# Transformer block: normalised input, two kinds of attention heads, MLP, final norm

A Trainium2 kernel in Tile, and a series of changes to it. Each change is traced through the code, then its result is given.

The kernel keeps fp32 accuracy by splitting operands into F32R high and low parts and issuing three matmuls per product in `mm3`. It transposes and scales `x`, computes the first values directly, and computes most of the other value columns in two groups of seven products over sums of quadrants; attention, output projection, MLP and final norm follow. In the value and attention stages a `Plan` collects jobs with planned times and `run` sorts them by time and then by insertion, so the planned time sets the order in which instructions are written. PE multiplies into PSUM, ACT and DVE make the parts and sums, and SP moves most of the data. Tracked reads, writes and slot releases order the engines along that written order.

## The inputs

The reference program's inputs, by name, type and shape:

~~~text
x: float32 [1, 512, 2048]
g_attn: float32 [1, 2048]
w_in: float32 [1, 2048, 6152]
b_f: float32 [1, 8]
g_out_sb: float32 [1, 1024]
g_out_fox: float32 [1, 1024]
w_out: float32 [1, 2048, 2048]
g_mlp: float32 [1, 2048]
w_up: float32 [1, 2048, 8192]
w_down: float32 [1, 8192, 2048]
g_final: float32 [2048]
~~~

## The kernel

This version passes the check below. Parts that the changes do not touch are left out, as marked.

~~~python
from contextlib import ExitStack
import concourse.bass as bass
import concourse.tile as tile
from concourse import mybir
from concourse._compat import with_exitstack
from concourse.masks import make_identity
F32 = mybir.dt.float32
F32R = mybir.dt.float32r
AF = mybir.ActivationFunctionType
ALU = mybir.AluOpType
PSUM = bass.MemoryType.PSUM
P = 128
NT = 512
TB = NT // P
D = 2048
KC = D // P
NH = 8
DFF = 4 * D
EPS = 1e-6
SCALE = P ** -0.5
NEG = -1.0e30
WSB = NH * P
O1 = 6 * WSB
NU = DFF // P // 2
NV = 3 * P
OFF_Q = [896, 1024, 512, 0]
OFF_T = [0, 512, 1024, 896]
@with_exitstack
def block_kernel(ctx, tc, x, g_attn, w_in, b_f, g_out_sb, g_out_fox, w_out, g_mlp, w_up, w_down, g_final, y):
# ... lines 30 to 34 left out
    cp = ctx.enter_context(tc.tile_pool(name="const", bufs=1))
    wp = ctx.enter_context(tc.tile_pool(name="w", bufs=3))
    gates = cp.tile([P, TB, NH], F32, name="gates")
    cp.tile([P, 64], F32, name="pad0")
    pad = ctx.enter_context(tc.tile_pool(name="pad", bufs=1, side="right"))
    pad.tile([P, 120], F32, name="pad2")
    dp = ctx.enter_context(tc.tile_pool(name="dp", bufs=1, space=bass.MemoryType.DRAM))
# ... lines 42 to 51 left out
    def hi_lo(n):
# ... lines 53 to 56 left out
        return [wp.tile([P, 2 * NT], F32R, tag=f"w{c}", name=f"w{c}")[:, :n] for c in "hl"]
    def mm3(out, sh, sl, mh, ml, first, last):
        pe.matmul(out, sh, mh, start=first, stop=False, skip_group_check=True)
        pe.matmul(out, sh, ml, start=False, stop=False, skip_group_check=True)
        return pe.matmul(out, sl, mh, start=False, stop=last, skip_group_check=True)
# ... lines 62 to 67 left out
    def row_rstd(ss, name):
        v = cp.tile([P, TB], F32, name=name + "v")
        dve.tensor_reduce(v, ss, axis=mybir.AxisListType.X, op=ALU.add)
        dve.tensor_scalar(v, v, 1.0 / D, EPS, op0=ALU.mult, op1=ALU.add)
        a = cp.tile([P, TB], F32, name=name + "a")
        b = cp.tile([P, TB], F32, name=name + "b")
        rsqrt(v, v, a, b)
        return v
    def u_tile(c):
        return tuple(up.tile([P, NT], F32R, tag=f"u{p}{c}", name=f"u{p}") for p in "hl")
    ident = cp.tile([P, P], F32, name="ident")
    make_identity(nc, ident)
    g_rows = cp.tile([KC, P], F32, name="g_rows")
    act.dma_start(g_rows, g_attn[0].rearrange("(h p) -> h p", p=P))
    act.preload_act_table_set("natural_log_exp_and_others")
    g_in = cp.tile([P, KC], F32, name="g_in")
    g_rest = cp.tile([P, KC + 2 * NH], F32, name="g_rest")
    g_up, g_sb, g_fx = g_rest[:, :KC], g_rest[:, KC:KC + NH], g_rest[:, KC + NH:]
    bf = cp.tile([P, NH], F32, name="bf")
    eps = cp.tile([P, 1], F32, name="eps")
    pool.memset(eps, EPS)
    cp.tile([P, 8], F32, name="pad1")
    sums = cp.tile([P, TB, 4], F32, name="ss1")
    ss1, last_sum, before_last = sums[:, :, :2], sums[:, 0, 2:3], sums[:, 1, 2:3]
    ss2 = cp.tile([P, TB, 4], F32, name="ss2")
    ss3 = cp.tile([P, TB, 4], F32, name="ss3")
    wsums = dp.tile([P, NH // 2, 4, 2, 2, NT], F32, name="wsums")
    vd = [dp.tile([P, TB, 2 * P], F32, name="vd0")] + [dp.tile([P, TB, 2 * NV], F32, name=f"vd{i}") for i in (1, 2)]
    ckd = dp.tile([NH, NT], F32, name="ckd")
    whigh = dp.tile([P, NH // 2, 2, NT], F32, name="whigh")
    wraws = [dp.tile([P, NH // 2, 2, 2, NT], F32, name=f"wraws{p}") for p in (1, 2)]
    A_ORDER = (1, 4, 5, 6, 2, 7, 3)
    ROOMS = [f"f{c}{p}" for c in "hl" for p in A_ORDER]
    EARLY = [ROOMS[i] for i in (0, 1, 2, 3, 12, 13, 6, 7)]
    form1 = ctx.enter_context(tc.tile_pool(name="form1", bufs=1, reuse_waits="tile"))
    h4 = [[form1.tile([P, 4, NT], F32R, tag=EARLY[2 * i + j], name=f"h{c}{i}") for j, c in enumerate("HL")] for i in range(KC // 4)]
# ... lines 104 to 108 left out
    def v_columns(h):
        return 2 * WSB + h * P if h < NH else o0 + 2 * WSB + (h - NH) * P
    class Plan:
        def __init__(self):
            self.jobs = []
        def at(self, t, f, *args):
            self.jobs.append((t, len(self.jobs), f, args))
        def run(self):
            for _, _, f, args in sorted(self.jobs, key=lambda j: j[:2]):
                f(*args)
    class Piece:
        def __init__(self, src, a, b):
            self.src, self.a, self.b = src, a, b
        def load(self):
            self.raw = wp.tile([P, self.a, self.b], F32, tag="wraw", name="wraw")
            sp.dma_start(self.raw, self.src)
        def source(self):
            return self.raw
        def cast(self):
            self.hi, self.lo = (w.rearrange("p (a b) -> p a b", a=self.a) for w in hi_lo(self.a * self.b))
            act.copy(self.hi, self.source())
        def low(self):
            lows[0] = dve.tensor_tensor(self.lo, self.source(), self.hi.bitcast(F32), op=ALU.subtract)
        def plan(self, plan, load, cast, low):
            plan.at(load, self.load)
            plan.at(cast, self.cast)
            plan.at(low, self.low)
            return self
    def q_piece(i, which, half):
        h = order[i]
        c0 = (o0 if h >= NH else 0) + h % NH * P + which * WSB
        return Piece(w_in[half * K8 * P:(half + 1) * K8 * P, c0:c0 + P].rearrange("(a p) c -> p a c", p=P), K8, P)
# ... lines 141 to 143 left out
    with ExitStack() as stage:
        vf = stage.enter_context(tc.tile_pool(name="vf", bufs=1, reuse_waits="tile"))
        vq = [stage.enter_context(tc.tile_pool(name="vq0", bufs=1, side="right", reuse_waits="tile"))]
        vps = [stage.enter_context(tc.tile_pool(name=f"v{c}", bufs=1, space=PSUM, reuse_waits="tile")) for c in "xyz"]
        trp = stage.enter_context(tc.tile_pool(name="tr0", bufs=2, space=PSUM, reuse_waits="tile"))
        HALVES = slice(0, 4), slice(4, 8)
        x1 = vf.tile([P, 2, K8, 2 * P], F32, tag="e0", name="x1")
        x11, x21 = x1[:, 0], x1[:, 1]
        x12, f5 = (vf.tile([P, K8, 2 * P], F32, tag=f"e{i}", name=name) for i, name in ((1, "x12"), (2, "f5")))
        def bank(c):
            return vps["xyz".index(c)].tile([P, 2, NT], F32, tag=c, name=f"v{c}")
        def vtile(i):
            return vq[min(i, 1)].tile([P, K8, NV], F32, tag=f"q{i}", name=f"q{i}")
        def stored(i):
            return vq[0].tile([P, 2, NV], F32, tag=f"s{i}", name=f"s{i}")
        vrows = w_in.rearrange("(s a p) c -> s p a c", s=2, p=P)
        xr_cm = tc.tile_pool(name="xr", bufs=1, side="right", reuse_waits="tile")
        xr = xr_cm.__enter__()
        xt = [xr.tile([P, 2, TB, NT], F32, name=f"x{c}") for c in "ab"]
        plan = Plan()
        def x_block(k):
            c = k // 4
            return xt[c % 2][:, c // 2]
        def load_x(k, n):
            i = k % 4
            sp.dma_start(x_block(k)[:, :, i * P:(i + n) * P], xq[:, :, k * P:(k + n) * P])
        def columns(out, v, n):
            ps = trp.tile([P, NT], F32, tag="tr", name="trg")
            pe.transpose(ps[:, :n], v, ident[:n, :n])
            dve.tensor_copy(out, ps[:, :n])
        turned = {}
        def turn_x(k):
            ps = turned[k] = trp.tile([P, NT], F32, tag="tr", name="tr")
            for t in range(TB):
                pe.transpose(ps[:, t * P:(t + 1) * P], x_block(k)[:, t, k % 4 * P:(k % 4 + 1) * P], ident)
        def x_high(k):
            act.mul(hH[k], turned[k], g_in[:, k:k + 1])
        def x_low(k):
            dve.scalar_tensor_tensor(hL[k], turned[k], g_in[:, k:k + 1], hH[k].bitcast(F32), op0=ALU.mult, op1=ALU.subtract)
        def x_more(k):
            act.mul(x1[:, :, k, :], turned[k].rearrange("p (s n) -> p s n", s=2), g_in[:, k:k + 1])
        def x_sum(k):
            g, a = g_in[:, k:k + 1], k - K8
            dve.scalar_tensor_tensor(f5[:, a, :], turned[k][:, 2 * P:], g, x21[:, a, :], op0=ALU.mult, op1=ALU.add)
            dve.tensor_scalar(x12[:, a, :], turned[k][:, :2 * P], g, None, op0=ALU.mult)
        def square_x(half, t):
            x_ = xt[half][:, :, t, :]
            act.activation(x_, x_, AF.Square, accum_out=ss1[:, t, half:half + 1])
        Y, Z = bank("y"), bank("z")
# ... lines 193 to 195 left out
        w_of = {}
        def first_values(j, piece, i, half):
            for t in (2 * half, 2 * half + 1):
                ts = slice(t * P, (t + 1) * P)
                mm3(first_ps[t][:, :m], hH[j][:, ts], hL[j][:, ts], piece.hi[:, i, :], piece.lo[:, i, :], j == 0, j == KC - 1)
# ... lines 201 to 203 left out
        LOADS = {0: 1, 1: 1, 2: 2, 4: 4}
# ... lines 205 to 246 left out
        TV = mm_at[KC - 1] + step - 0.2
        rows_ = xr.tile([KC + 2 * NH, P], F32, name="rows")
# ... lines 249 to 254 left out
        def take_rows():
            columns(g_rest, rows_, KC + 2 * NH)
            dve.tensor_scalar(g_rest[:, KC:], g_rest[:, KC:], -0.5 / P, None, op0=ALU.mult)
        plan.at(mm_at[3] - 0.8, load_rows)
        plan.at(TV + 0.6, take_rows)
        def sums_of_x(p, a):
            out, u, v = {7: (x21, x11, x21), 6: (x11, f5, x11)}[p]
            dve.tensor_tensor(out[:, a], u[:, a], v[:, a], op=ALU.subtract)
        plan.at(mm_at[5] - 0.7, sums_of_x, 7, HALVES[0])
        plan.at(mm_at[6] - 0.7, sums_of_x, 6, HALVES[0])
        plan.at(TV + 0.9, sums_of_x, 7, HALVES[1])
        for t in range(TB):
            plan.at(TV - 2.4 + (0, 1.8, 3.6, 5.6)[t], square_x, 1, t)
        S = {}
        first_v = [None]
        def copy_first(i, ps):
            if i == 0:
                first_v[0] = wp.tile([P, TB, 2 * P], F32, tag="wraw", name="v0")
# ... lines 273 to 276 left out
        plan.at(TV + 4.3, copy_first, 0, Y)
        plan.at(TV + 6.5, copy_first, 1, Z)
        class Product(Piece):
            def __init__(self, p, group, a, T, first):
                self.p, self.a0, self.T, self.group = p, a, T, group
                self.a, self.b, self.first = 2, NV, first
                self.names = {1: ("11",), 2: ("21",), 3: ("22",), 5: ("11", "12", "11"), 6: ("11", "22", "11"),
                              4: ("21", "21", "11"), 7: ("12", "22", "12")}[p]
            def source(self):
                return quads[self.group][self.names[0]][:, self.a0:self.a0 + 2]
            def sum(self):
                out, u, v = (quads[self.group][n][:, self.a0:self.a0 + 4] for n in self.names)
                dve.tensor_tensor(out, u, v, op=ALU.subtract)
# ... lines 290 to 304 left out
        def new_bank(T, c):
            T[0] = bank(c)
        TP = 8.45
        def product(p, group, T, t, new=None, leads=(6.4, 4.2, 2.6)):
            if new is not None:
                plan.at(t - 0.01, new_bank, T, new)
            for n, a in enumerate(range(0, K8, 2)):
                w = Product(p, group, a, T, new is not None)
                tm = t + TP / 4 * n
                if len(w.names) > 1 and a % 4 == 0:
                    plan.at(tm - leads[0], w.sum)
                if group == 1 and p == 2:
                    plan.at(t + (-3.3, -1.5, 0.3, 2.3)[n], w.cast)
                    plan.at(t + (-1.5, -0.3, 2.2, 4.0)[n], w.low)
                elif group == 1 and p == 1:
                    plan.at(t + (-3.35, -1.25, 0.85, 2.95)[n], w.cast)
                    plan.at(t + (-2.45, -0.15, 1.95, 4.15)[n], w.low)
                else:
                    plan.at(tm - leads[1], w.cast)
                    plan.at(tm - leads[2], w.low)
                plan.at(tm, w.multiply)
        PLACES = {5: (3, 4), 6: (5, 6), 7: (1, 2)}
        f3 = []
        def last_sum_of_x(a):
            f = wp.tile([P, 4, 2 * P], F32, tag="wraw", name="f3")
            dve.tensor_tensor(f, x12[:, a], x11[:, a], op=ALU.subtract)
            f3.append(f)
        def form_tiles(p):
            if p == 3:
                t_ = vf.tile([P, 2, K8, 2 * P], F32R, tag="e0", name="s3")
                S[p] = [t_[:, 0], t_[:, 1]]
            else:
                S[p] = [vf.tile([P, K8, 2 * P], F32R, tag=f"e{i}", name=f"s{p}") for i in PLACES[p]]
        def form_source(p, i):
            return f3[i] if p == 3 else {5: f5, 6: x11, 7: x21}[p][:, HALVES[i]]
        def form_high(p, i):
            if i == 0:
                form_tiles(p)
            act.copy(S[p][0][:, HALVES[i]], form_source(p, i))
        def form_low(p, i):
            dve.tensor_tensor(S[p][1][:, HALVES[i]], form_source(p, i), S[p][0][:, HALVES[i]].bitcast(F32), op=ALU.subtract)
        def make_left(p, high, low):
            for i in range(2):
                plan.at(TV + high[i], form_high, p, i)
                plan.at(TV + low[i], form_low, p, i)
        keep = {}
        def saved(name, tile_, T, t0):
            out = keep[name] = tile_()
            for i in range(2):
                act.mul(out[:, i, :], T[0][:, i, :NV], r1s[0][:, t0 + i:t0 + i + 1])
        def added(name, T, t0, group, j):
            out = keep[name]
            for i in range(2):
# ... lines 358 to 360 left out
        r1_ab = [cp.tile([P, TB], F32, name=f"r1{c}") for c in "vab"]
# ... lines 362 to 367 left out
        def take_r1():
# ... lines 369 to 372 left out
            r1s[0] = v
        plan.at(TV + 5.0, r1_begin)
        plan.at(TV + 7.5, take_r1)
        plan.at(TV + 2.5, sums_of_x, 6, HALVES[1])
        for i in range(2):
            plan.at(TV + (3.1, 25.9)[i], last_sum_of_x, HALVES[i])
        def third():
            return wp.tile([P, 2, NV], F32, tag="wraw", name="s2")
        def open_quads():
            xr_cm.__exit__(None, None, None)
            vq.append(stage.enter_context(tc.tile_pool(name="vq1", bufs=1, side="right", reuse_waits="tile")))
            for name, i in (("11", 1), ("12", 2), ("22", 3)):
                load_quadrant(1, name, i)
        plan.at(TV + 3.6, open_quads)
        for group in (1, 2):
            t = TV + 7 * TP * (group - 1)
            T = {c: [None] for c in "xyz"}
            X4 = [None]
            product(2, group, T["x"], t, "x", (6.9, 4.3, 2.4) if group == 2 else (0, 0, 0))
            plan.at(t + TP + (5.0 if group == 1 else 0.6), saved, "11", lambda: stored(0), T["x"], 0)
            product(1, group, T["y"], t + TP, "y")
            plan.at(t + 2 * TP + (4.6 if group == 1 else 0.6), added, "11", T["y"], 0, group, 0)
            product(5, group, T["z"], t + 2 * TP, "z")
            plan.at(t + 3 * TP + 0.6, saved, "22", lambda: stored(1), T["z"], 2)
            product(6, group, T["y"], t + 3 * TP)
            plan.at(t + 4 * TP + 0.6, saved, "12", lambda: stored(0), T["y"], 0)
            product(4, group, X4, t + 4 * TP, "x")
            product(7, group, T["y"], t + 5 * TP)
            plan.at(t + 6 * TP + 0.5, added, "22", T["y"], 2, group, 1)
            plan.at(t + 6 * TP + 0.5, saved, "21", third, T["y"], 2)
            plan.at(t + 6 * TP + 1.9, added, "21", X4, 2, group, 0)
            product(3, group, T["z"], t + 6 * TP)
            plan.at(t + 7 * TP + 0.6, added, "12", T["z"], 0, group, 1)
            if group == 1:
                make_left(5, (8.0, 10.2), (9.2, 11.8))
                make_left(6, (12.5, 18.5), (16.2, 20.0))
                make_left(7, (28.4, 31.5), (30.0, 33.2))
                make_left(3, (40.0, 44.0), (42.2, 46.0))
                plan.at(t + 5 * TP - 1.0, load_quadrant, 2, "21", 0)
                plan.at(t + 5 * TP - 0.9, load_quadrant, 2, "11", 1)
                plan.at(t + 6 * TP - 1.0, load_quadrant, 2, "12", 2)
                plan.at(t + 7 * TP - 1.0, load_quadrant, 2, "22", 3)
        first_piece.plan(plan, TV + 13 * TP, TV + 14 * TP - 3.5, TV + 14 * TP - 1.5)
        plan.run()
    acc_cms = [tc.tile_pool(name=f"acc{c}", bufs=2, space=PSUM, reuse_waits="tile") for c in "ab"]
    accs = [cm.__enter__() for cm in acc_cms]
    acc_turn = [0]
    class acc:
        @staticmethod
        def tile(*args, **kwargs):
            acc_turn[0] += 1
            return accs[1 - acc_turn[0] % 2].tile(*args, **kwargs)
    mixp_cm = tc.tile_pool(name="mix", bufs=1, side="right", reuse_waits="tile")
    mixp = mixp_cm.__enter__()
    mixed = mixp.tile([P, 2 * NH, NT], F32, name="mixed")
    up_cm = tc.tile_pool(name="u", bufs=1, side="right", reuse_waits="tile")
    up = up_cm.__enter__()
    with tc.tile_pool(name="att", bufs=1, side="right", reuse_waits="tile") as at, \
            tc.tile_pool(name="attp", bufs=1, space=PSUM, reuse_waits="tile") as atp:
        def wide(name, dt=F32):
            return at.tile([P, 1280], dt, tag=name, name=name)
        wide("w"), wide("ph"), wide("pl", F32R)
        utri = at.tile([P, P], F32R, name="utri")
        onesr = at.tile([P, P], F32R, name="onesr")
        rb = at.tile([P, NT], F32, name="rb")
        cq = at.tile([P, TB, NH], F32, name="cq")
        lf = at.tile([P, TB, 2 * NH], F32R, name="lf")
        fe = at.tile([P, TB, NH], F32, name="fe")
# ... lines 441 to 443 left out
        tri = at.tile([P, P], F32, tag="uh5", name="tri")
        pool.memset(tri, 0.0)
        pool.affine_select(out=tri, in_=tri, compare_op=ALU.is_gt, fill=1.0, base=0, pattern=[[-1, P]], channel_multiplier=1)
        one = at.tile([P, P], F32, tag="ul5", name="one")
        pool.memset(one, 1.0)
        def widen_r1():
            w = now["rw"] = at.tile([P, NT], F32, tag="uh4", name="rw")
            for t in range(TB):
                dve.tensor_copy(w[:, t * P:(t + 1) * P], r1[:, t:t + 1].to_broadcast([P, P]))
        def turn_r1():
            now["rb"] = atp.tile([P, NT], F32, tag="o", name="trb")
            for t in range(TB):
                pe.transpose(now["rb"][:, t * P:(t + 1) * P], now["rw"][:, t * P:(t + 1) * P], ident)
# ... lines 457 to 467 left out
        def gates_3():
            cps = now["cps"] = atp.tile([P, TB, 2 * NH], F32, tag="o", name="cps")
# ... lines 470 to 473 left out
        def gates_4():
            act.copy(cq, now["cps"][:, :, :NH])
            dve.tensor_tensor(cq, cq, now["cps"][:, :, NH:], op=ALU.add)
        def gates_5():
            cT = now["cT"] = atp.tile([P, NT], F32, tag="o", name="cT")
            for t in range(TB):
                pe.transpose(cT[:NH, t * P:(t + 1) * P], cq[:, t, :], ident)
        def gates_6():
            ckT = at.tile([NH, NT], F32, tag="ul4", name="ckT")
            act.mul(ckT, now["cT"][:NH, :], -1.0)
            sp.dma_start(ckd, ckT)
        def project(i, which, piece, half, k0, k1):
            if half == 0 and k0 == 0:
                ps_of[i, which] = acc.tile([P, NT], F32, tag="acc", name="accq")
# ... lines 488 to 490 left out
        def scale_u(i, which):
            f = now["qf"] = at.tile([P, NT], F32, tag="uh4", name="qf")
# ... lines 493 to 497 left out
        def high_u(i, which):
            u_of[i, which] = u_tile(i % 2 * 2 + which)
            act.copy(u_of[i, which][0], now["qf"])
        def low_u(i, which):
            hi, lo = u_of[i, which]
            dve.tensor_tensor(lo, now["qf"], hi.bitcast(F32), op=ALU.subtract)
        def v_tiles():
            return tuple(at.tile([P, TB, 2 * P], F32R, tag=f"v{c}", name=f"v{c}", bufs=2) for c in "hl")
        def load_v(n):
            group, i = [(0, 0), (1, 0), (1, 1), (1, 2), (2, 0), (2, 1), (2, 2)][n]
            now["vr"] = at.tile([P, TB, 2 * P], F32, tag="vr", name="vr")
            sp.dma_start(now["vr"], vd[group][:, :, i * 2 * P:(i + 1) * 2 * P])
        def high_v(n):
            v_of[n] = v_tiles()
            if n == 0:
                for t in range(TB):
                    act.mul(v_of[n][0][:, t], now["vr"][:, t], r1[:, t:t + 1])
            else:
                act.copy(v_of[n][0], now["vr"])
        def low_v(n):
            vh, vl = v_of[n]
            if n == 0:
# ... lines 520 to 523 left out
        def rows(w):
            return [w[:, OFF_Q[i]:OFF_Q[i] + (i + 1) * P] for i in range(TB)]
# ... lines 526 to 529 left out
        class Head:
            def __init__(self, i):
                self.i, self.h = i, order[i]
            def scores(self):
                q, k = u_of[self.i, 0], u_of[self.i, 1]
                s = atp.tile([P, 1536], F32, tag="s", name="s")
# ... lines 536 to 542 left out
                def start():
                    self.w = wide("w")
                    act.activation(self.w, self.s, AF.Abs)
                def soft():
                    act.activation(self.w, self.w, AF.Exp, scale=-1.0)
                    act.activation(self.w, self.w, AF.Ln, bias=1.0)
                def maxed():
                    dve.scalar_tensor_tensor(self.w, self.s, 0.0, self.w, op0=ALU.max, op1=ALU.add)
                    causal(self.w, ALU.is_gt, 0.0)
# ... lines 552 to 555 left out
                def weights():
                    act.activation(self.w, self.w, AF.Exp)
                    causal(self.w, ALU.is_gt, 0.0)
                for dt, f in ((8.45, start), (9.75, soft), (12.4, maxed), (15.2, scan), (20.1, weights)):
                    plan.at(t + dt, f)
            def plan_fox(self, plan, t):
                h = self.h - NH
                def load():
                    self.cb = at.tile([P, NT], F32, tag="ul5", name="cb")
                    sp.dma_start(self.cb, ckd[h:h + 1, :].to_broadcast([P, NT]))
# ... lines 566 to 570 left out
                def maxed():
                    ml = at.tile([P, P], F32, tag="ml", name="ml")
# ... lines 573 to 576 left out
                def soft():
                    for i, r in enumerate(rows(self.w)):
                        act.activation(r, r, AF.Exp, bias=self.mx[:, i:i + 1], accum_out=self.l[:, i:i + 1])
# ... lines 580 to 585 left out
            def turn(self):
                w = self.w
                pt = self.pt = atp.tile([P, 1536], F32, tag="s", name="pt")
# ... lines 589 to 592 left out
            def p_high(self):
                if self.i < 2 * NH - 1:
                    self.ph, self.pl = wide("ph", F32R), wide("pl", F32R)
                else:
                    both = at.tile([P, 2, 1280], F32R, tag="ws", name="p_last")
                    self.ph, self.pl = both[:, 0], both[:, 1]
                act.copy(self.ph, self.pt[:, :1280])
            def p_low(self):
                dve.tensor_tensor(self.pl, self.pt[:, :1280], self.ph.bitcast(F32), op=ALU.subtract)
            def product(self):
                v, hs = v_of[self.i // 2], slice(self.i % 2 * P, (self.i % 2 + 1) * P)
                if self.i == 2 * NH - 1:
                    oq = atp.tile([P, 1536], F32, tag="s", name="oq")
                    self.o, self.q = oq[:, :NT], oq[:, NT:2 * NT]
                else:
                    self.o, self.q = atp.tile([P, NT], F32, tag="o", name="o"), None
                for j in range(TB):
                    n = NT - j * P
                    js = slice(OFF_T[j], OFF_T[j] + n)
                    last_heads[0] = mm3(self.o[:, j * P:], v[0][:, j, hs], v[1][:, j, hs], self.ph[:, js], self.pl[:, js], j == 0, j == TB - 1)
            def square(self):
                if self.i == 2 * NH - 1:
                    self.os, self.ra = (at.tile([P, NT], F32, name=f"{c}_last") for c in ("os", "ra"))
                else:
                    self.os = at.tile([P, NT], F32, tag="ul4", name="os")
                    self.ra = at.tile([P, NT], F32, tag="uh5", name="ra")
                if self.i == 2 * NH - 2:
                    n1 = at.tile([P, 2 * NT], F32, tag="vh", name="n1", bufs=2)
                    n2 = at.tile([P, 2 * NT], F32R, tag="vl", name="n2", bufs=2)
# ... lines 622 to 628 left out
            def square_low(self):
                dve.tensor_tensor(self.sl, self.sq, self.sh.bitcast(F32), op=ALU.subtract)
            def norm_sums(self):
                if self.q is None:
                    self.q = atp.tile([P, NT], F32, tag="o", name="ssq")
                pe.matmul(self.q, onesr, self.sh, start=True, stop=False)
                last_heads[1] = pe.matmul(self.q, onesr, self.sl, start=False, stop=True)
            def norm_1(self):
                act.activation(self.ra, self.q, AF.Ln, scale=1.0 / P, bias=eps)
                act.activation(self.ra, self.ra, AF.Exp, scale=-0.5)
# ... lines 639 to 645 left out
        class WeightSums:
            def __init__(self, m, ds, place):
                self.m, self.ds, self.place, self.n = m, ds, place, len(ds) * NT
            def load(self, sides=(0, 1)):
                if 0 in sides:
                    self.b = self.place()
# ... lines 652 to 655 left out
            def high(self, i):
                self.both = at.tile([P, 2, NT], F32R, tag="thi", name="tboth")
                act.copy(self.both[:, 0], self.q[(0, 2)[i]][:, :NT])
            def low(self, i):
                dve.tensor_tensor(self.both[:, 1], self.q[(0, 2)[i]][:, :NT], self.both[:, 0].bitcast(F32), op=ALU.subtract)
                sp.dma_start(wraws[i][:, self.m // 2, :, self.m % 2], self.both.bitcast(F32))
            def sum(self, i):
                out, u, v = ((0, 1, 0), (1, 3, 1), (3, 3, 0), (2, 2, 3))[i]
                dve.tensor_tensor(self.q[out], self.q[u], self.q[v], op=ALU.subtract)
            def high_6(self):
                self.hi = at.tile([P, 2, NT], F32R, tag="thi", name="thi")[:, 0]
                act.copy(self.hi, self.q[3][:, :NT])
            def low_6(self):
                t2 = self.q[3][:, :NT]
                dve.tensor_tensor(t2.bitcast(F32R), t2, self.hi.bitcast(F32), op=ALU.subtract)
                sp.dma_start(whigh[:, self.m // 2, self.m % 2], self.hi.bitcast(F32))
            def store(self, q0=0, q1=4):
                sp.dma_start(wsums[:, self.m // 2, q0:q1, self.ds[0]:self.ds[0] + len(self.ds), self.m % 2],
                             self.b[:, q0:q1].rearrange("p q (d c) -> p q d c", c=NT))
        def whole(m, t):
            w = WeightSums(m, (0, 1), lambda: mixed[:, :NH].rearrange("p (q a) n -> p q (a n)", a=2))
            for dt, f in ((-15.0 if m else 6.5, lambda: w.load((0,))), (2.7 if m else 6.6, lambda: w.load((1,))),
                          (21.5, lambda: w.high(0)), (22.3, lambda: w.low(0)), (TPER + 1.75, lambda: w.high(1)),
                          (TPER + 2.5, lambda: w.low(1)), (TPER + 3.3, lambda: w.sum(0)), (TPER + 6.7, lambda: w.sum(1)), (TPER + 6.8, lambda: w.store(0, 2)),
                          (TPER + 9.2, lambda: w.sum(2)), (TPER + 17.5, lambda: w.sum(3)),
                          (2 * TPER + 1.75, w.high_6), (2 * TPER + 2.5, w.low_6), (2 * TPER + 2.6, lambda: w.store(2, 4))):
                plan.at(t + dt, f)
        def half(m, d, n):
            t = TPER * n
            w = WeightSums(m, (d,), lambda: at.tile([P, 2, 1280], F32, tag="ws", name="ws")
                           .rearrange("p a b -> p (a b)")[:, :4 * NT].rearrange("p (q n) -> p q n", q=4))
            jobs = [(17.6 if n == 8 else 8.3, w.load)]
            if d == 0:
                c, a = (23.2, (1.75, 2.4, 3.1, 3.8, 5.6, 6.4)) if n > 7 else (16.4, (5.5, 6.3, 7.0, 9.0, 12.0, 17.4))
                jobs += [(c, lambda: w.high(0)), (c + 0.7, lambda: w.low(0)), (c + 1.2, lambda: w.sum(0)), (c + 2.0, lambda: w.sum(1))]
                jobs += [(TPER + dt, f) for dt, f in zip(a, (lambda: w.high(1), lambda: w.low(1), lambda: w.sum(2), lambda: w.sum(3), w.high_6, w.low_6))]
                jobs += [(TPER + a[-1] + 0.1, w.store)]
            else:
                at_ = (23.7, 24.4, 25.1, TPER + 2.4) if n > 8 else [TPER + dt for dt in (2.4, 3.1, 6.4, 7.1)]
                jobs += [(dt, lambda j=j: w.sum(j)) for j, dt in enumerate(at_)] + [(at_[-1] + 0.1, w.store)]
            for dt, f in jobs:
                plan.at(t + dt, f)
        def last_values(pieces, step, t):
            if step == 0 and t == 0:
                banks = [accs[1].tile([P, NT], F32, tag="acc", name="accv") for _ in range(2)]
                now["v"] = [banks[t_ // 2][:, t_ % 2 * 2 * P:(t_ % 2 + 1) * 2 * P] for t_ in range(TB)]
            ts = slice(t * P, (t + 1) * P)
            for i in range(4):
                k = 4 * step + i
                mm3(now["v"][t], hH[k][:, ts], hL[k][:, ts], pieces[step].hi[:, i, :], pieces[step].lo[:, i, :],
                    k == 0 and t % 2 == 0, k == KC - 1)
# ... lines 707 to 711 left out
        TRI, TPER = 0.681, 27.05
# ... lines 713 to 715 left out
        for n in range(2 * NH + 1):
# ... lines 717 to 755 left out
            if 0 <= i_s < 2 * NH:
                H = heads[i_s]
# ... lines 758 to 764 left out
                if i_s % 2 == 0 and i_s < 2 * NH - 2:
                    p_ = i_s // 2
                    plan.at(t - 12.0, load_v, p_)
                    plan.at(t + (5.4 if i_s >= NH else 16.5), high_v, p_)
                    plan.at(t + (6.3 if i_s >= NH else 23.65), low_v, p_)
            if 0 <= i_o < 2 * NH - 2:
                H = heads[i_o]
                plan.at(t + 0.68, H.product)
                plan.at(t + 2.7, H.square)
                plan.at(t + 4.6, H.square_low)
# ... lines 775 to 777 left out
        for i, dt in ((2 * NH - 2, 1.0), (2 * NH - 1, 3.0)):
            H = heads[i]
            plan.at(t_end + dt, H.product)
            plan.at(t_end + dt + 2.0, H.square)
            plan.at(t_end + dt + 3.7, H.square_low)
            plan.at(t_end + dt + 4.5, H.norm_sums)
            plan.at(t_end + dt + 5.0, H.norm_1)
            plan.at(t_end + dt + 6.3, H.norm_2)
        for dt, f in ((5.4, widen_r1), (6.0, turn_r1), (6.7, lambda: act.copy(rb, now["rb"])), (6.8, gates_1), (8.0, gates_2), (10.8, gates_3),
                      (12.0, gates_4), (13.4, gates_5), (14.0, gates_6)):
            plan.at(dt, f)
        for m in range(4):
            whole(m, TPER * 2 * m)
        for m in range(4, NH):
            half(m, 0, 2 * m - 1)
            half(m, 1, 2 * m)
# ... lines 794 to 798 left out
    form2 = ctx.enter_context(tc.tile_pool(name="form2", bufs=1, reuse_waits="tile"))
    class form:
        @staticmethod
        def tile(*args, tag, **kwargs):
            return (form1 if tag in EARLY else form2).tile(*args, tag=tag, **kwargs)
    G_ORDER = (1, 2, 6, 5, 7, 3, 4)
    G = {p: [form.tile([P, NH, 2 * P], F32R, tag=ROOMS[2 * i + c], name=f"g{p}") for c in range(2)]
         for i, p in enumerate(G_ORDER)}
    F = {p: [None, None] for p in A_ORDER}
    def f_parts(p, a):
        t_ = F[p][a // 2 % 2]
        return [t_[:, a // 4 * 2 + a % 2, c, :] for c in range(2)]
    def f_both(p, a):
        return F[p][a // 2 % 2][:, a // 4 * 2 + a % 2].rearrange("p c n -> p (c n)")
    PAIRS = (0, 1, 4, 5, 6, 7, 2, 3)
    sm = ctx.enter_context(tc.tile_pool(name="sm", bufs=2, reuse_waits="tile"))
    xp_cm = tc.tile_pool(name="xp", bufs=1, reuse_waits="tile")
    xp = xp_cm.__enter__()
    ops, turns = ExitStack(), ExitStack()
    trp = turns.enter_context(tc.tile_pool(name="tr1", bufs=2, space=PSUM, side="right", reuse_waits="tile"))
    xd = [dp.tile([P, TB, NT], F32, name=f"xd{n}") for n in range(4)]
# ... lines 820 to 831 left out
    def a_form(p, c, out, s=None):
        split(*out, a_source(p, c, s))
    class Unit:
        def __init__(self, u):
            self.u = u
            cols = slice(2 * u * P, 2 * (u + 1) * P)
            rows_ = w_up.rearrange("(a i p) f -> i p a f", i=2, p=P)
            self.rows = rows_[0][:, :, cols], rows_[1][:, :, cols]
            self.b = []
            if u >= 2:
                self.load(0)
                self.load(1)
            self.A = None
            self.both = u >= 2
        def load(self, i, a=slice(0, KC // 2)):
            if a.start == 0:
                self.raw = rw.tile([P, KC // 2, 2 * P], F32, tag="rw", name="wu")
# ... lines 849 to 861 left out
        def room(self, p):
            return [w.rearrange("p (a b) -> p a b", b=P) for w in hi_lo(2 * NT)]
# ... lines 864 to 868 left out
        def multiply(self, p, parts):
            hi, lo = parts
            if self.A is None:
                self.A, self.C, self.B = (ups.tile([P, NT], F32, tag=c, name=f"ps{c}") for c in "acb")
# ... lines 873 to 887 left out
            return ins
        def product(self, p):
            ins = self.multiply(p, self.parts(p))
            self.finish(p)
            return ins
        def copies(self, p):
            if p == 6:
                if self.u % 2 == 0:
                    hidden[0] = sg[0].tile([P, 2, 2, NT], F32, tag="c", name="c", bufs=2)
                self.pair = hidden[0]
                self.c = hidden[0][:, self.u % 2]
                self.m6 = sm.tile([P, 2 * P], F32, tag="m6", name="m6l")
            if p == 2:
                self.l = sg[0].tile([P, 2, NT], F32, tag="l", name="l")
# ... lines 902 to 922 left out
        def finish(self, p):
# ... lines 924 to 930 left out
            if p == 2:
                if self.u % 2 == 0:
                    hidden[0] = rw.tile([P, 2, 2, NT], F32, tag="rw", name="c")
# ... lines 934 to 936 left out
            if p in (1, 6, 7):
                self.m = sm.tile([P, 2 * P], F32, tag="m6" if p == 6 else "m", name=f"s{p}", bufs=2 if p == 6 else 1)
# ... lines 939 to 953 left out
    aps, bps, cps = (ops.enter_context(tc.tile_pool(name=f"{c}ps", bufs=1, space=PSUM, reuse_waits="tile")) for c in "abc")
    A, B, C = (q.tile([P, 2, NT], F32, name=f"acco{c}") for c, q in zip("abc", (aps, bps, cps)))
    A, B = (A, B), (B, A)
    S_OF = xp.tile([P, NH, 2 * P], F32, tag="hr1", name="s12")
    out_rows = w_out.rearrange("(m s p) c -> s p m c", s=2, p=P)
    def g_form(p, *parts):
        for m0, m1 in parts:
            a_form(p, mixed[:, 2 * m0:2 * m1].rearrange("p (m s) n -> p m s n", s=2), [g[:, m0:m1, :] for g in G[p]])
    def parts_at(pool_, tag):
        t_ = pool_.tile([P, 2, 2 * NT], F32R, tag=tag, name="wx")
        return [t_[:, 0], t_[:, 1]]
    px_cm = tc.tile_pool(name="px", bufs=1, reuse_waits="tile")
# ... lines 966 to 984 left out
    def out_weights(p, db, m0):
        raw = wp.tile([P, 2, NT], F32, tag="wraw", name="wo")
# ... lines 987 to 996 left out
    def begin(t, j, db):
        if t + j + db == 0:
            quarter[t, j] = wp.tile([P, 2, NT], F32, tag="wraw", name="x2")
        else:
            quarter[t, j] = xp.tile([P, 2, NT], F32, tag="x2", name="x2", bufs=3)
# ... lines 1002 to 1007 left out
    def turn_quarter(t0, j, db):
        n = 2 * j + db
        x_ = quarter[t0, j]
        if hr[db][j] is None:
            hr[db][j] = xp.tile([P, 2, 2, NT], F32, tag=f"hr{j}", name="hr")
        for a in range(2):
            tr = trp.tile([P, 2, 2 * P], F32, tag="tr", name="tr1")
# ... lines 1015 to 1023 left out
    def take_squares():
        t0, n, x_ = squares.pop(0)
        for t in range(2):
            act.activation(x_[:, t, :], x_[:, t, :], AF.Square, accum_out=ss2[:, 2 * t0 + t, n:n + 1])
    def left_form(p, db, j):
        if F[p][db] is None:
            F[p][db] = form.tile([P, 4, 2, 2 * P], F32R, tag=f"f{'hl'[db]}{p}", name=f"f{p}")
        a_form(p, hr[db][j], [F[p][db][:, 2 * j:2 * j + 2, c, :] for c in range(2)])
    pending = []
    for db in range(2):
# ... lines 1034 to 1057 left out
        for i, p in enumerate(G_ORDER):
# ... lines 1059 to 1073 left out
            if db == 0 and p == 5:
# ... lines 1075 to 1077 left out
                rw = ctx.enter_context(tc.tile_pool(name="rw", bufs=5, side="right", reuse_waits="tile"))
# ... lines 1079 to 1108 left out
    ups_cm = tc.tile_pool(name="ups", bufs=2, space=PSUM, reuse_waits="tile")
    ups = ups_cm.__enter__()
    GROUPS = [(0, 3), (3, 3)] + [(u, 4) for u in range(6, NU - 2, 4)]
    ufd, at_unit = {}, {}
    for u0, n in GROUPS:
        ufd[u0, n] = {p: dp.tile([P, 2, n, 2 * P], F32, name=f"ufd{p}_{u0}") for p in range(1, 8)}
        for j in range(n):
            at_unit[u0 + j] = (u0, n), j
    usd = [dp.tile([P, 2, 2, NT], F32, name=f"usd{u}") for u in range(2)]
    def form_steps(p, c, u):
        src = a_source(p, c)
        yield
        st = wp.tile([P, 2, 2, 2 * P], F32R, tag="wraw", name="st")
# ... lines 1122 to 1130 left out
    def last_steps(u, h):
        yield
        st = wp.tile([P, 2, NT], F32R, tag="wraw", name="su")
# ... lines 1134 to 1137 left out
    ORDER = (1, 5, 2, 6, 3, 7, 4)
    UF_AT = dict(zip(ORDER, (1, 5, 6, 2, 7, 4, 3)))
    SUM_AT = dict(zip(ORDER[1:], (1, 5, 6, 2, 7, 4)))
    QUADS = [[2, 3], [4, 7]]
    M, uf = {}, {}
    def x2(t, n):
        return M[QUADS[t // 2][n // 2]][:, t % 2, n % 2, :]
    def load_uf(p, group):
        uf[p] = form.tile([P, 2, group[1], 2 * P], F32R, tag=f"fh{UF_AT[p]}", name=f"uf{p}")
        sp.dma_start(uf[p].bitcast(F32), ufd[group][p])
    def load_b(group, db):
# ... lines 1149 to 1151 left out
        for s in range(2):
            for j in range(2):
                t_ = rw.tile([P, n, NT], F32, tag="rw", name="wd")
# ... lines 1155 to 1176 left out
    def down_take(p, db, ps, first):
        if first:
            if p not in M:
                M[p] = form.tile([P, 2, 2, NT], F32, tag=f"fl{SUM_AT[p]}", name=f"m{p}")
# ... lines 1181 to 1183 left out
    def down_room(m):
        return [w.rearrange("p (a b) -> p a b", a=m) for w in hi_lo(m * NT)]
    def second(p, b, db, n):
        src = down_source(p, b, 0, n)
        ps = M1[db] if p == 1 else dps.tile([P, 2, NT], F32, tag="dps", name="accd")
# ... lines 1189 to 1195 left out
    def add_residual(p, db):
        t0, j = {2: (0, 0), 3: (0, 1), 4: (1, 0), 7: (1, 1)}[p]
        r = wp.tile([P, 2, NT], F32, tag="wraw", name="xr")
# ... lines 1199 to 1230 left out
    v2 = cp.tile([P, TB], F32, name="v2")
    dve.tensor_reduce(v2, ss2, axis=mybir.AxisListType.X, op=ALU.add)
    dve.tensor_scalar(v2, v2, 1.0 / D, EPS, op0=ALU.mult, op1=ALU.add)
    ev = cp.tile([P, TB], F32, name="ev")
    dve.scalar_tensor_tensor(ev, v2, EPS, v2, op0=ALU.mult, op1=ALU.mult)
    xp_cm.__exit__(None, None, None)
    hx = ctx.enter_context(tc.tile_pool(name="hx", bufs=1, reuse_waits="tile"))
    more_parts.append(lambda: parts_at(hx, "hx"))
    sg_cm = tc.tile_pool(name="sg", bufs=1, reuse_waits="tile")
    sg.append(sg_cm.__enter__())
    turns.close()
    mps_cm = tc.tile_pool(name="mps", bufs=1, space=PSUM, side="right", reuse_waits="tile")
    mps = mps_cm.__enter__()
    M1 = [mps.tile([P, 2, NT], F32, tag="m1", name="m1_0")]
    todo += [(q, hidden[0], 0) for q in A_ORDER]
    class FirstDown:
        def source(self, i):
            return b_first[0][:, 2 * i:min(2 * i + 2, GROUPS[0][1])]
        def room(self, i):
            m = min(2, GROUPS[0][1] - 2 * i)
            return [w.rearrange("p (a b) -> p a b", a=m) for w in hi_lo(m * NT)]
        def multiply(self, i, parts):
            multiply_down(M1[0], 1, 2 * i, *parts, i == 0, i == 1)
        def copies(self, i):
            pass
# ... lines 1256 to 1261 left out
    def at_step(k):
        return (made[steps[k][0]], steps[k][1]) if 0 <= k < len(steps) else (None, None)
    def step_source(k):
        w, p = at_step(k)
        if w is not None and k not in srcs and k not in rooms:
            srcs[k] = w.source(p)
# ... lines 1268 to 1328 left out
    mps2_cm = tc.tile_pool(name="mps2", bufs=1, space=PSUM, side="right", reuse_waits="tile")
    mps2 = mps2_cm.__enter__()
    M1.append(mps2.tile([P, 2, NT], F32, tag="m1", name="m1_1"))
    dps_cm = tc.tile_pool(name="dps", bufs=2, space=PSUM, reuse_waits="tile")
# ... lines 1333 to 1336 left out
    def last_weights(n, at_):
        raw = rw.tile([P, 4, NT], F32, tag="rw", name="wl")
# ... lines 1339 to 1344 left out
    def in_form(p):
        return lambda shape, name: form.tile(shape, F32R, tag=f"fh{UF_AT[p]}", name=name)
# ... lines 1347 to 1358 left out
    def down_at(k):
        g, db, i, p, u0 = down[k]
        return g, db, i, p, u0, min(2, GROUPS[g][1] - u0)
    with tc.manual_schedule(engines={pe.engine, act.engine, dve.engine}):
        for k in range(-4, len(down)):
# ... lines 1364 to 1391 left out
            if g == 2 and spare is None:
                sg_cm.__exit__(None, None, None)
                spare = ctx.enter_context(tc.tile_pool(name="spare", bufs=1, reuse_waits="tile"))
# ... lines 1395 to 1397 left out
            if u0 == 0 and p != 1:
                banks[g, db, i, p] = dps.tile([P, 2, NT], F32, tag="dps", name="accd")
# ... lines 1400 to 1409 left out
    in_w = lambda shape, name: wp.tile(shape, F32R, tag="wraw", name=name)
    last_hidden(0, in_w, in_w)
    last_weights(0, [lambda shape, name, i=i: spare.tile(shape, F32R, name=name) for i in range(2)])
# ... lines 1413 to 1417 left out
    both = form.tile([P, 2, 2, NT], F32R, tag=f"fh{UF_AT[1]}", name="us1")
    last_hidden(1, *(lambda shape, name, i=i: both[:, i] for i in range(2)))
    def closing(db, *sums):
        for o, a, b_ in sums:
            dve.tensor_tensor(*(M1[db] if i == 1 else M[i][:, :, db, :] for i in (o, a, b_)), op=ALU.add)
    def last_product(t, n, *banks):
# ... lines 1424 to 1431 left out
        for j, (ps, cols) in enumerate(zip(banks, parts)):
            x2_ = x2(t, n)[:, cols]
            ins = dve.tensor_tensor(x2_, x2_, ps[:, cols], op=ALU.add)
            junk = spare.tile([P, NT], F32, tag="junk", name="junk3")
# ... lines 1436 to 1443 left out
    def mean_square(t, tile):
        v, c = tile, 4 if t < TB - 1 else 3
        dve.tensor_reduce(v, ss3[:, t, :c], axis=mybir.AxisListType.X, op=ALU.add)
        dve.tensor_scalar(v, v, 1.0 / D, ev[:, t:t + 1], op0=ALU.mult, op1=ALU.add)
    def last_row(t):
        v, a, b_ = (cp.tile([P, 1], F32, name=f"{c}3{t}") for c in "vab")
# ... lines 1450 to 1484 left out
    gf = form.tile([P, D], F32, tag="fl3", name="gf")
    sp.dma_start(gf, g_final.unsqueeze(0).to_broadcast([P, D]))
    act.mul(gf, gf, -0.5)
    last_piece = spare.tile([P, NT], F32, name="last")
    homes = [(mps, "m1"), (mps2, "m1"), (dps, "dps"), (dps, "dps")]
    def two_banks(i):
        return homes[i][0].tile([P, 2, NT], F32, tag=homes[i][1], name="acce")
# ... lines 1492 to 1515 left out
_INS = ["x", "g_attn", "w_in", "b_f", "g_out_sb", "g_out_fox", "w_out", "g_mlp", "w_up", "w_down", "g_final"]
_OUTS = [((1, 512, 2048), "float32")]
def kernel(**inputs):
# ... lines 1519 to 1525 left out
    for name in _INS:
        a = _np.ascontiguousarray(inputs[name])
        arrays[f"in_{name}_dram"] = a
        args.append(nc.dram_tensor(f"in_{name}_dram", a.shape, _mybir.dt.from_np(a.dtype), kind="ExternalInput").ap())
    for i, (shape, dtype) in enumerate(_OUTS):
        dt = _mybir.dt.from_np(_np.dtype(dtype))
        args.append(nc.dram_tensor(f"out_{i}_dram", shape, dt, kind="ExternalOutput").ap())
# ... lines 1533 to 1538 left out
~~~

## The check

Each version is built for the chip and then run in the instruction-level simulator with its race detector on. The run must end, and the outputs must be finite and agree with the reference within bounds. A version can fail by a data race (a PSUM bank conflict among them), a semaphore race, a deadlock, NaN or inf, wrong values, a read of memory that it has not written, or a refusal by the build. The simulator fills memory that was never written with NaN and refuses most reads of bytes that still belong to an earlier tile. Tile gives a tile its slot at its first write; tiles of one tag take their slots in the order in which the code first writes them, while other ready work may be reordered; a deadlock over slots is found when the kernel is built.

## Change 1, to the kernel above

~~~diff
--- before.py
+++ after.py
@@ -406,8 +406,8 @@
             if group == 1:
                 make_left(5, (8.0, 10.2), (9.2, 11.8))
                 make_left(6, (12.5, 18.5), (16.2, 20.0))
-                make_left(7, (28.4, 31.5), (30.0, 33.2))
-                make_left(3, (40.0, 44.0), (42.2, 46.0))
+                make_left(7, (27.5, 30.0), (29.0, 33.0))
+                make_left(3, (38.0, 45.6), (40.2, 47.0))
                 plan.at(t + 5 * TP - 1.0, load_quadrant, 2, "21", 0)
                 plan.at(t + 5 * TP - 0.9, load_quadrant, 2, "11", 1)
                 plan.at(t + 6 * TP - 1.0, load_quadrant, 2, "12", 2)
~~~

The change moves the planned times of the form_high and form_low steps that make_left places for products 7 and 3 in group 1, some earlier and some later. Two things are to be checked: whether the last reads of x11 and x21 come before form_tiles(3) takes tag e0 for s3, and whether each half of S[7] and S[3] is written before its product multiplies with it.

Tag `e0` has one slot in pool `vf`, and `x1` holds it; `x11` and `x21` are its two sides. `x11` is read by `sums_of_x` up to TV + 2.5, by `last_sum_of_x` at TV + 3.1 and 25.9, and by product 6's forms from TV + 12.5 to 20.0. `x21` is read by product 7's forms, now at TV + 27.5, 29.0, 30.0 and 33.0. `form_tiles(3)` runs in `form_high` at TV + 38.0. Every reader stands before it, so `e0` is released.

With `TP = 8.45`, product 7 in group 1 starts at TV + 42.25 and product 3 at TV + 50.7. Their last parts are planned at TV + 33.0 and TV + 47.0, so both halves are written first.

The earlier `form_tiles(7)` takes `e1` and `e2` at TV + 27.5. `x12` is last read at TV + 25.9 and `f5` by `form_low` of product 5 at TV + 11.8. Both slots are free, and the values stay right.

Verdict: it passes the check.

Result: the version passed the check.

## Change 2, to the kernel above

~~~diff
--- before.py
+++ after.py
@@ -274,8 +274,8 @@
             act.copy(gates[:, 2 * i:2 * i + 2], ps[:, :, 2 * P:m])
             if i == 1:
                 sp.dma_start(vd[0], first_v[0])
-        plan.at(TV + 4.3, copy_first, 0, Y)
-        plan.at(TV + 6.5, copy_first, 1, Z)
+        plan.at(TV + 1.0, copy_first, 0, Y)
+        plan.at(TV + 4.0, copy_first, 1, Z)
         class Product(Piece):
             def __init__(self, p, group, a, T, first):
                 self.p, self.a0, self.T, self.group = p, a, T, group
@@ -305,7 +305,7 @@
         def new_bank(T, c):
             T[0] = bank(c)
         TP = 8.45
-        def product(p, group, T, t, new=None, leads=(6.4, 4.2, 2.6)):
+        def product(p, group, T, t, new=None, leads=(6.9, 4.3, 2.4)):
             if new is not None:
                 plan.at(t - 0.01, new_bank, T, new)
             for n, a in enumerate(range(0, K8, 2)):
~~~

The change plans the two copy_first steps earlier and alters the default leads of product, so that sums and casts come earlier and lows later. Two things are to be checked: whether Y and Z hold every term of first_values when copy_first reads them, and whether each Product.sum follows the last cast and low that read the part of quads it overwrites.

`first_values` closes each sum at `j == KC - 1`, whose place is `mm_at[KC - 1]`, and `TV = mm_at[KC - 1] + step - 0.2`. The copies now stand step + 0.8 and step + 3.8 after that place, so block 15's whole step is written before either, and the copies wait for those matmuls. The banks change owner at TV + 8.44 for "y" and TV + 16.89 for "z", after both copies.

Multiplies are 2.1125 apart. Product 5 overwrites the two parts of "11" at t + TP + 1.55 and + 5.775. Product 1's last lows on them are at t + TP - 0.15 and + 4.15 in group 1, and - 0.29 and + 3.94 in group 2. Product 6 stands against product 5 with the same - 0.29 and 3.94 before 1.55 and 5.775. "21" was last cast by product 2, and "12" last read by product 5's sum, spans earlier.

A cast 4.3 ahead follows the multiply three pieces back, 6.34 ahead, so three `wh` slots suffice.

Verdict: it passes the check.

Result: the version passed the check.

## Change 3, to the kernel above

~~~diff
--- before.py
+++ after.py
@@ -373,7 +373,7 @@
             r1s[0] = v
         plan.at(TV + 5.0, r1_begin)
         plan.at(TV + 7.5, take_r1)
-        plan.at(TV + 2.5, sums_of_x, 6, HALVES[1])
+        plan.at(TV + 1.0, sums_of_x, 6, HALVES[1])
         for i in range(2):
             plan.at(TV + (3.1, 25.9)[i], last_sum_of_x, HALVES[i])
         def third():
~~~

The change plans sums_of_x for product 6 on HALVES[1] at TV + 1.0 instead of TV + 2.5. Two things are to be checked: whether sums_of_x for product 7 has read the second half of x11 before this step overwrites it, and whether x_sum has written all of the second half of f5 by then.

For product 7, `sums_of_x` computes x21 = x11 - x21 on blocks 4 to 7 of the half at TV + 0.9. For product 6 it computes x11 = f5 - x11 on the same blocks, now at TV + 1.0. `Plan.run` sorts by time, both are DVE instructions, and the write of `x11` is recorded after the read. Product 7's sum has therefore taken the old `x11`.

`x_sum(k)` writes `f5[:, a, :]` with a = k - K8, so this half belongs to k = 12 to 15, and each call reads `x21[:, a, :]`. The step at TV + 0.9 replaces exactly that `x21`. In the kernel above those four calls must already stand before it, and the diff moves none of them. `f5` is complete at TV + 1.0.

The new `x11` is read later: `form_high` of product 6 at TV + 18.5 and `last_sum_of_x` at TV + 25.9; the one at TV + 3.1 reads the other half. The step allocates no tile, so no slot changes hands.

Verdict: it passes the check.

Result: the version passed the check.

## Change 4, to the kernel above

~~~diff
--- before.py
+++ after.py
@@ -388,10 +388,10 @@
             t = TV + 7 * TP * (group - 1)
             T = {c: [None] for c in "xyz"}
             X4 = [None]
-            product(2, group, T["x"], t, "x", (6.9, 4.3, 2.4) if group == 2 else (0, 0, 0))
-            plan.at(t + TP + (5.0 if group == 1 else 0.6), saved, "11", lambda: stored(0), T["x"], 0)
-            product(1, group, T["y"], t + TP, "y")
-            plan.at(t + 2 * TP + (4.6 if group == 1 else 0.6), added, "11", T["y"], 0, group, 0)
+            product(2, group, T["x"], t, "x", (6.9, 4.3, 2.4) if group == 2 else (0, 4.0, 2.2))
+            plan.at(t + TP + 0.6, saved, "11", lambda: stored(0), T["x"], 0)
+            product(1, group, T["y"], t + TP, "y", (6.9, 4.3, 2.4) if group == 2 else (0, 2.2, 1.1))
+            plan.at(t + 2 * TP + 0.6, added, "11", T["y"], 0, group, 0)
             product(5, group, T["z"], t + 2 * TP, "z")
             plan.at(t + 3 * TP + 0.6, saved, "22", lambda: stored(1), T["z"], 2)
             product(6, group, T["y"], t + 3 * TP)
~~~

The change passes new leads to product for products 2 and 1, and plans group 1's saved and added steps for "11" at 0.6 after their products' spans. Two things are to be checked: whether r1s[0] and the sums in T["x"] are complete when saved reads them, and whether group 2's casts for product 1 get wh and wl slots that earlier multiplies can release.

`take_r1` sets `r1s[0]` at TV + 7.5. Product 2's four multiplies into `T["x"]` stand at TV, + 2.11, + 4.23 and + 6.34. `saved` now stands at TV + 9.05, so it finds the scale and waits for complete sums; bank "x" changes owner only at TV + 33.79. `added` stands at TV + 17.5, between product 1's last multiply at TV + 14.79 and product 6's first into the same bank at TV + 25.35. `stored(0)` is taken again at TV + 34.4, for "12".

In group 1 the casts and lows of products 2 and 1 use literal times, and their `names` hold one entry each, so the new group 1 leads are never read. In group 2, piece n is cast at tm - 4.3, and the multiply three pieces back stands at tm - 6.34. At most pieces n, n - 1 and n - 2 hold `wh`, which has three slots. At the low, tm - 2.4, the multiply two pieces back (tm - 4.23) has passed, so two `wl` slots are held. Product 2 has the same leads, and product 5 casts later, at 4.2. Product 5's sums over "11" stand 2.05 and 6.28 after product 1's start, past product 1's last lows on those parts at - 0.29 and + 3.94.

Verdict: it passes the check.

Result: the version passed the check.
